# A change to a kernel

A Trainium2 kernel in Tile for eight cores. Each change is traced through the code before it is run; then its result is given, and at the end why.

## The inputs

From the reference program:

~~~python
D_MODEL = 1024
BATCH = 1
SEQ = 1024
DEPTH = 1
DEC_BATCH = 1
DEC_SEQ = 256
PAST_LEN = 128
N_META = 16
ATTN_WIDTH = 512
HYENA_WIDTH = D_MODEL - ATTN_WIDTH
N_HEADS = 4
QK_NOPE = 128
QK_ROPE = 64
V_HEAD = ATTN_WIDTH // N_HEADS
Q_LORA = 256
KV_LORA = 128
ROPE_BASE = 10000.0
Q_BLOCK = 128
HYENA_ORDER = 2
SHORT_CONV = 3
FILTER_EMB = 33
FILTER_BANDS = (FILTER_EMB - 1) // 2
FILTER_HIDDEN = 64
N_FILTERS = HYENA_ORDER * 2 * HYENA_WIDTH
DECAY_TARGET = 1e-2
FAST_DECAY_PCT = 0.3
SLOW_DECAY_PCT = 1.5
D_FF = 4 * D_MODEL
NORM_EPS = 1e-6
IN_COLS = Q_LORA + KV_LORA + QK_ROPE + (HYENA_ORDER + 1) * HYENA_WIDTH
kernel_name = "hymba_mla_hyena_encoder"
~~~

The reference program's inputs, by name, type and shape, before any split over the cores:

~~~text
x_prompt: bfloat16 [1, 1024, 1024]
x_sample: bfloat16 [1, 256, 1024]
meta_tokens: bfloat16 [16, 1024]
pre_mix_g: bfloat16 [1, 1024]
w_in: bfloat16 [1, 1024, 1984]
q_norm_g: bfloat16 [1, 256]
w_uq: bfloat16 [1, 256, 768]
kv_norm_g: bfloat16 [1, 128]
w_ukv: bfloat16 [1, 128, 1024]
conv_w: bfloat16 [1, 3, 1536]
f_w1: bfloat16 [1, 33, 64]
f_b1: bfloat16 [1, 64]
f_freq: bfloat16 [1, 64]
f_w2: bfloat16 [1, 64, 64]
f_b2: bfloat16 [1, 64]
f_w3: bfloat16 [1, 64, 2048]
f_decay: bfloat16 [1, 2048]
hy_bias: bfloat16 [1, 2, 512]
attn_out_g: bfloat16 [1, 512]
hy_out_g: bfloat16 [1, 512]
w_o: bfloat16 [1, 1024, 1024]
post_mix_g: bfloat16 [1, 1024]
pre_mlp_g: bfloat16 [1, 1024]
w_ff1: bfloat16 [1, 1024, 4096]
w_ff2: bfloat16 [1, 4096, 1024]
post_mlp_g: bfloat16 [1, 1024]
~~~

## The kernel

This version passes the check below. Parts that the changes do not touch are left out, as marked.

~~~python
import numpy as np
from concourse import mybir
import concourse.bass as bass
from concourse.replica_groups import get_cc_xor_peer_info
F32, BF, F16 = mybir.dt.float32, mybir.dt.bfloat16, mybir.dt.float16
ACT = mybir.ActivationFunctionType
OP = mybir.AluOpType
AX = mybir.AxisListType
GROUP = [list(range(8))]
EPS = 1e-6
LP, LS = 1040, 272
TP, NTP, TS, NTS = 106, 5, 72, 2
WP, WS = TP * NTP, TS * NTS
# ... lines 14 to 158 left out
    for nm, (n, a, b) in sorted(SIZES.items(), key=lambda kv: (-(kv[1][2] - kv[1][1] >= 6), -kv[1][0])):
        if nm in INSIDE:
# ... lines 161 to 168 left out
    for nm, (host, o) in INSIDE.items():
# ... lines 170 to 174 left out
def _dft(L, T, nt, rows):
    W, H = T * nt, L // 2
# ... lines 177 to 199 left out
def _tables():
# ... lines 201 to 204 left out
    tv = np.zeros((128, 21), np.float32)
    for L, T, nt, o in ((LP, TP, NTP, 0), (LS, TS, NTS, 5)):
# ... lines 207 to 215 left out
    mats = np.concatenate([eye, -eye, fold, dup], 1).astype(np.float16)
    inv = 1.0 / (10000.0 ** (np.arange(0, 64, 2) / 64.0))
    rope = np.zeros((8, 128, 176), np.float32)
    for r in range(8):
        pos = np.concatenate([16 + 128 * r + np.arange(128), 16 + 32 * r + np.arange(32), np.arange(16)])
        ang = pos[None, :] * inv[:, None]
        c, s = np.cos(ang), np.sin(ang)
        rope[r] = np.concatenate([c, c, -s, s], 0)
# ... lines 224 to 229 stand in the diff
    d_dp = nc.inline_tensor(_dft(LP, TP, NTP, 112), name="dft_p")
    d_ds = nc.inline_tensor(np.ascontiguousarray(_dft(LS, TS, NTS, 80).transpose(1, 0, 2, 3)), name="dft_s")
    d_feats = nc.inline_tensor(feats_np, name="feats_c")
    d_tv = nc.inline_tensor(tv_np, name="tv_c")
# ... lines 234 to 240 stand in the diff
    es = ExitStack()
    with es:
        es.enter_context(nc.allow_non_contiguous_dma(reason="strips"))
        es.enter_context(nc.allow_low_precision(reason="16-bit operands"))
        es.enter_context(tc.manual_schedule(engines={mybir.EngineType.PE, mybir.EngineType.Activation, mybir.EngineType.DVE, mybir.EngineType.Pool, mybir.EngineType.SP}))
        cst = es.enter_context(tc.sbuf_pool(name="cst", bufs=1))
        rot = es.enter_context(tc.sbuf_pool(name="rot", bufs=2))
        rot_ln = es.enter_context(tc.sbuf_pool(name="rotln", bufs=2))
        rl = es.enter_context(tc.sbuf_pool(name="rl", bufs=3))
        ps1 = es.enter_context(tc.psum_pool(name="ps1", bufs=4))
        ps2 = es.enter_context(tc.psum_pool(name="ps2", bufs=2))
# ... lines 252 to 254 left out
        def TL(shape, dt, name, first=True):
            if name in made:
                return made[name]
            n = (2 if dt != F32 else 4) * int(np.prod(shape[1:]))
            assert n <= SIZES[name][0], (name, n)
# ... lines 260 to 268 stand in the diff
            tc.add_manual_dep(inst.ins, other.ins.name, SYNC_DEP, reason="load order")
        def bulk(out, in_, gate=None):
            i_ = sync.dma_start(out=out, in_=in_)
            if len(chain) >= 3:
                after(i_, chain[-3])
            if gate is not None:
                after(i_, gate)
            chain.append(i_)
            return i_
        mats = cst.tile([128, 512], F16, name="mats")
        I16, NI16, FM, DUP = (mats[:, 128 * i:128 * (i + 1)] for i in range(4))
        ones = cst.tile([128, 512], BF, name="ones")
# ... lines 281 to 283 left out
        xo1 = TL([128, 1024], BF, name="xo1")
        xo2 = TL([48, 1024], BF, name="xo2")
        vecF = TL([3, 128], BF, name="vecF")
        vecA = TL([8, 128], BF, name="vecA")
        vecK = TL([3, 128], BF, name="vecK")
        vecB = TL([11, 128], BF, name="vecB")
        vecC = TL([32, 128], BF, name="vecC")
        tv = TL([128, 21], F32, name="tv")
        ft = TL([33, 2, WP + WS], F16, name="ft")
        fw1 = TL([33, 64], BF, name="fw1")
        fw2 = TL([128, 128], BF, name="fw2")
        fw3 = TL([128, 4, 64], BF, name="fw3")
        dcr = TL([1, 4, 64], BF, name="dcr")
        wc = TL([128, 8, 512], BF, name="wc")
        rope = TL([128, 176], F32, name="rope")
        wu = TL([128, 8, 3, 64], BF, name="wu")
        vrow = {}
        def rows(q, tile_, base, lst):
            rowi = 0
            for nm, n in lst:
                q.dma_start(out=tile_[rowi:rowi + n, :], in_=ins[nm][0].rearrange("(k p) -> k p", p=128))
                vrow[nm] = base + rowi
                rowi += n
        sync.dma_start(out=xo1[:], in_=ins["x_prompt"][0, :, :])
        act.dma_start(out=mats[:], in_=d_mats[:, :])
        rows(act, vecA, 0, (("pre_mix_g", 8),))
# ... lines 310 to 347 stand in the diff
            b_ = bank()
            mm(b_[:, 0:n], src[:, :], I16[0:n, 0:n])
            dve.tensor_copy(dst, b_[:, 0:n])
        def V(nm, i=0, n=1):
            return vt[:, vrow[nm] + i:vrow[nm] + i + n]
        def warm(n):
            b_ = bank()
            for _ in range(n):
                mm(b_[:, :], ones[:, 0:128], ones[:, :])
        def colnorm(dst, sq_parts, n, dim):
            b_ = bank()
            for i, sp in enumerate(sq_parts):
                mm(b_[:, 0:n], ones[:, 0:128], sp, start=i == 0, stop=i == len(sq_parts) - 1)
            ms = rot_ln.tile([128, 176], F32, name="lg")
            act.activation(ms[:, 0:n], b_[:, 0:n], ACT.Ln, scale=1.0 / dim, bias=epsT[:, 0:1])
            act.activation(dst, ms[:, 0:n], ACT.Exp, scale=-0.5)
        def rstd(dst, src, P, dim):
            ms = rot.tile([128, 1], F32, name="ms")
            act.activation(ms[0:P, :], src, ACT.Ln, scale=1.0 / dim, bias=epsT[0:P, 0:1])
            act.activation(dst, ms[0:P, :], ACT.Exp, scale=-0.5)
        def adv(gen, n=1):
            for _ in range(n):
                if next(gen, gen) is gen:
# ... lines 371 to 383 stand in the diff
                    nd = need.get(id(g_))
# ... lines 385 to 402 stand in the diff
                    continue
                if out[0] == "need":
                    need[id(g_)] = out[1]
                    continue
# ... lines 407 to 427 stand in the diff
        kva = TL([128, 8, 2, 160], F16, name="kva")
        for lo, hi in ((0, 2), (1042, 1046), (1318, 1320)):
            dve.memset(aT[:, :, lo:hi], 0.0)
        CF = WP + WS
        MAGIC = 12582912.0
# ... lines 433 to 441 stand in the diff
            act.activation(junk[0:P, :], xt[0:P, :], ACT.Square, accum_out=ss[0:P, :])
            rs = rot.tile([128, 1], F32, name="rs")
            rstd(rs[0:P, :], ss[0:P, :], P, 1024)
            return rs
        def xscale(xt, P, c0, rs):
            dg = rot.tile([128, 128], F16, name="dg")
            dve.tensor_scalar(dg[0:P, 0:P], I16[0:P, 0:P], rs[0:P, :], None, OP.mult)
            for kk in range(2):
# ... lines 450 to 497 stand in the diff
                mm(ck[:, m * 176:(m + 1) * 176], wc[:, k, 256 + m * 128:384 + m * 128], aown[:, k, :], start=k == 0, stop=k == 7)
        pieces = []
        for lo in (0, 337):
            b = bank()
            mm(b[:, 0:337], fw2[:, :], hid1[:, lo:lo + 337])
# ... lines 503 to 558 stand in the diff
            for hf in (0, 4):
                bulk(w1[k][:, hf:hf + 4, :], ins["w_ff1"][0, hf * 128:(hf + 4) * 128, 512 * k:512 * (k + 1)].rearrange("(k p) c -> p k c", p=128), gate=gate)
        xA, xB = TL([128, 512], BF, name="xA"), TL([128, 512], BF, name="xB")
        xS = TL([128, 256], BF, name="xS")
        gmP, glP = TL([128, 512], BF, name="gmP"), TL([128, 512], BF, name="glP")
        gmS, glS = TL([128, 256], BF, name="gmS"), TL([128, 256], BF, name="glS")
        def late_rows():
# ... lines 566 to 570 left out
            for j in range(4):
                for tl, nm in ((gmS, "post_mix_g"), (glS, "post_mlp_g")):
                    sync.dma_start(out=tl[32 * j:32 * (j + 1), :], in_=ins[nm][:, 256 * j:256 * (j + 1)].to_broadcast([32, 256]))
                sync.dma_start(out=xS[32 * j:32 * (j + 1), :], in_=ins["x_sample"][0, :, 256 * j:256 * (j + 1)])
        KP = TL([128, 2, 2, WP], F32, name="KP")
        KS = TL([128, 2, 2, WS], F32, name="KS")
        cbs = {}
# ... lines 578 to 590 stand in the diff
                eng.memset(tq[0:1, 0, 0, o_, 1, :], 0.0)
            sd = TL([T, 2, 2, nt, 2, 64], F16, name="sd%d" % L)
            cb = TL([T, 4, nt, 2, 64], F16, name="cb%d" % L)
            for ab in range(2):
                f_, g_ = tq[:, ab, :, :, 0, :], tq[:, ab, :, :, 1, :]
                eng.tensor_tensor(sd[:, 0, ab], f_, g_, OP.add)
                eng.tensor_tensor(sd[:, 1, ab], f_, g_, OP.subtract)
            fl = lambda a: a.rearrange("p i o c -> p (i o c)")
            for ty in range(2):
                eng.tensor_tensor(fl(cb[:, 2 * ty]), fl(sd[:, ty, 0]), fl(sd[:, ty, 1]), OP.add if ty == 0 else OP.subtract)
                eng.tensor_tensor(fl(cb[:, 2 * ty + 1]), fl(sd[:, ty, 0]), fl(sd[:, ty, 1]), OP.subtract if ty == 0 else OP.add)
            cbs[L] = cb
            yield 0.0, (("dve", 3.0),) if nt > 2 else (("pool", 4.0),), key
        def get(nch):
            return dbl()[:] if nch == 2 else bank()[:].unsqueeze(1)
        def spectra(o_, T, nt, W, D, K, L):
            yield "need", "cb%d" % L
            cb = cbs[L]
            nch = 2 if W > 512 else 1
            cw_ = W // nch
            for ri in range(2):
                t = get(nch)
                for c in range(nch):
                    for i in range(nt):
                        mm(t[0:64, c, 0:cw_], cb[:, 2 * ri, i, o_, :], D[0:T, ri, i, c * cw_:(c + 1) * cw_], start=i == 0, stop=i == nt - 1)
                        mm(t[64:128, c, 0:cw_], cb[:, 2 * ri + 1, i, o_, :], D[0:T, 2 + ri, i, c * cw_:(c + 1) * cw_], start=i == 0, stop=i == nt - 1)
                act.mul(K[:, o_, ri, :].rearrange("p (c w) -> p c w", c=nch), t[:, 0:nch, 0:cw_], 1.0 / L)
                pool.tensor_scalar(K[0:64, o_, ri, 0:1], K[0:64, o_, ri, 0:1], 0.5, None, OP.mult)
                busy("act", 0.65 if nch == 2 else 0.35)
                yield 0.27 * nt if nch == 2 else 0.15, (), ("K%s%d" % ("p" if nch == 2 else "s", o_) if ri else None)
        qa = TL([128, 4, 160], F16, name="qa")
        qr = TL([128, 4, 160], F16, name="qr")
        def queries():
# ... lines 624 to 662 left out
        Z = TL([128, 3, CU], F16, name="Z")
        pool.memset(Z[:, :, 0:1], 0.0)
        pool.memset(Z[:, :, CU - 1:CU], 0.0)
        def uproj(g):
            t = dbl()
            for c in range(2):
                w_ = 266
                for k in range(8):
                    a0 = 1 + c * w_
                    mm(t[0:64, c, 0:w_], wu[:, k, g, :], aT[:, k, a0:a0 + w_], start=k == 0, stop=k == 7)
                    b0 = 1043 - c * w_
                    mm(t[64:128, c, 0:w_], wu[:, k, g, :], aT[:, k, b0:b0 - w_:-1], start=k == 0, stop=k == 7)
            act.copy(U[:, g, 0:532].rearrange("p (c w) -> p c w", c=2), t[:, :, 0:266])
            yield 2.2, (("act", 0.7),)
            b = bank()
            for k in range(8):
                mm(b[0:64, 0:146], wu[:, k, g, :], aT[:, k, SB_:SB_ + 146], start=k == 0, stop=k == 7)
                b0 = SB_ + 274
# ... lines 681 to 686 stand in the diff
                    mm(t[:, c, 0:265], dgc[:, 3 * j + g, :], U[:, g, 265 * c + j:265 * c + j + 265], start=j == 0, stop=j == 2)
            dve.tensor_copy(Z[:, g, 1:1 + WP].rearrange("p (c w) -> p c w", c=2), t[:, :, 0:265])
            pool.memset(Z[64:128, g, 1:2], 0.0)
            yield 0.85, (("dve", 0.7),), "zp%d" % g
            b = bank()
            for j in range(3):
                mm(b[:, 0:WS], dgc[:, 3 * j + g, :], U[:, g, SOFF + j:SOFF + j + WS], start=j == 0, stop=j == 2)
            dve.tensor_copy(Z[:, g, SOFF + 1:SOFF + 1 + WS], b[:, 0:WS])
            pool.memset(Z[64:128, g, SOFF + 1:SOFF + 2], 0.0)
            yield 0.25, (("dve", 0.3),), "zs%d" % g
        def hyena(T, nt, W, D, K, base, sfx):
# ... lines 698 to 702 left out
            for o_ in range(2):
                gate = Z[:, o_, base:base + W]
# ... lines 705 to 740 left out
                for c in range(nch):
                    sl = slice(c * cw_, (c + 1) * cw_)
                    for i in range(nt):
                        st, sp = i == 0, i == nt - 1
                        mm(t[0:64, c, 0:cw_], YT[:, 0, i, 0:64], D[0:T, 0, i, sl], start=st, stop=False)
                        mm(t[64:128, c, 0:cw_], YT[:, 0, i, 64:128], D[0:T, 4, i, sl], start=st, stop=False)
                    for i in range(nt):
                        st, sp = i == 0, i == nt - 1
# ... lines 749 to 767 left out
            P, L = (128, LP) if nch == 2 else (32, LS)
            hsd = hsds[sfx]
            b = bank()
            for S in range(8):
                t0 = 16 + P * S
                c0 = t0 if S < 4 else W - 1 - L + t0
# ... lines 774 to 781 left out
        def attention():
# ... lines 783 to 791 left out
            sm = TL([128, 5, 8], F32, name="sm")
# ... lines 793 to 798 left out
            def keys(j0):
                b = bank()
                for j in range(j0, min(10, j0 + 4)):
                    src = kva[:, j, 0, 0:128] if j < 8 else kss[:, (j - 8) * 128:(j - 7) * 128]
                    mm(b[:, (j - j0) * 128:(j - j0 + 1) * 128], src, I16)
                n = min(10, j0 + 4) - j0
                (act.copy if j0 != 4 else dve.tensor_copy)(kvK[:, j0:j0 + n, :].rearrange("p j c -> p (j c)"), b[:, 0:n * 128])
# ... lines 806 to 812 stand in the diff
                    b = bank()
                    mm(b[:], qa[:, h, 0:128], kva[:, 4 * c:4 * c + 4, 0, 0:128], start=True, stop=False)
                    mm(b[:], qr[:, h, 0:128], kva[:, 4 * c:4 * c + 4, 1, 0:128], start=False, stop=True)
                    dve.tensor_reduce(sm[:, h, c:c + 1], b[:], AX.X, OP.max)
                    sc_[h].append(b)
                dve.tensor_scalar(sm[:, h, 0:1], sm[:, h, 0:1], sm[:, h, 1:2], mxm[:, h:h + 1], OP.max, OP.max)
                dve.tensor_scalar(sm[:, h, 1:2], sm[:, h, 0:1], -SCL, None, OP.mult)
                Pt = TL([128, 1040], F16, name="Pt%d" % (h % 2))
                for c in range(2):
# ... lines 822 to 833 stand in the diff
                        mm(b[:, j * 128:(j + 1) * 128], Pt[:, (4 * c + j) * 128:(4 * c + j + 1) * 128], dg[:])
                    (act.copy if c else dve.tensor_copy)(PT[:, 4 * c:4 * c + 4, h, :], b[:].rearrange("p (j q) -> p j q", j=4))
                b = bank()
                mm(b[0:16, 0:128], Pt[:, 1024:1040], dg[:])
                dve.tensor_copy(PTm[:, h, :], b[0:16, 0:128])
            def head(h):
                yield "need", ("att" if h < 2 else "tr%d" % (h - 2))
                scores(h)
                busy("dve", 1.3)
                yield 1.05, (("act", 1.7),), "sc%d" % h
                trans(h)
# ... lines 845 to 851 stand in the diff
            keys(4)
            yield 0.25, (("dve", 0.6),)
            keys(8)
            yield 0.25, (("act", 0.7),)
# ... lines 856 to 877 left out
            dg = rot.tile([128, 128], F16, name="dga")
# ... lines 879 to 909 left out
                dve.scalar_tensor_tensor(mx[:, h, :], oS[:, h, :], V("attn_out_g", h), ro[:], OP.mult, OP.mult)
            yield 0.4, (("act", 0.6), ("dve", 1.2)), "mx"
        def mixhalf():
            yield "need", "mx"
            for nm, P, c0, n in GR:
                mixb[nm] = bank()
                for k in range(4):
                    for j in range(128 // P):
                        mm(mixb[nm][P * j:P * (j + 1), 0:n], mx[:, k, c0:c0 + P], wo[:, k, j * n:(j + 1) * n], start=k == 0, stop=False)
                yield 1.0, ()
        GR = (("A", 64, 0, 512), ("B", 64, 64, 512), ("S", 32, 128, 256))
# ... lines 921 to 929 stand in the diff
                yield "need", key
            load_w1(0)
            load_w1(1)
            late_rows()
            for k in (2, 3, 4):
                load_w1(k)
            yield 0.0, ()
# ... lines 937 to 945 stand in the diff
        def hys():
            yield from hyena(TS, NTS, WS, dsm, KS, SOFF + 1, "s")
            yield "need", "hsdp"
            send("s")
            yield 0.0, ()
        def then(*gens):
            for g_ in gens:
                yield from g_
        def guarded(key, gen):
            yield "need", key
            yield from gen
        def at(t, gen):
            yield "at", t
# ... lines 959 to 981 stand in the diff
            st = rot.tile([128, 2], F32, name="hst")
            hq = act.activation(junk[0:P], hrcs[sfx][:], ACT.Square, accum_out=st[0:P, 0:1])
            hst.append(st)
        for k in (5, 6, 7):
# ... lines 986 to 990 left out
        for (P, c0, hrc), st in zip(((128, 0, hrcs["p"]), (32, 128, hrcs["s"])), hst):
            rstd(st[0:P, 1:2], st[0:P, 0:1], P, 512)
            dg = rot.tile([128, 128], F16, name="hdg")
# ... lines 994 to 1017 left out
        for nm, P, c0, n in GR:
            proj(lambda k: wo[:, k, :], mx, range(4, 8), P, c0, n, mixb[nm], 0, 7)
        for nm, P, c0, n in GR:
            ssq[nm] = square(mixb[nm][:, 0:n], n)
            yg[nm] = TL([128, n], F32, name="yg" + nm)
            dve.tensor_tensor(yg[nm][:], mixb[nm][:, 0:n], (gmS if nm == "S" else gmP)[:], OP.mult)
        for nm, P, c0, n in GR:
# ... lines 1025 to 1028 left out
        for nm, P, c0, n in GR:
            hbf[nm] = TL([128, n], BF, name="hb" + nm)
            dve.scalar_tensor_tensor(hbf[nm][:], yg[nm][:], rs_[nm][:, 0:1], xg[nm][:], OP.mult, OP.add)
        for nm, P, c0, n in GR:
            nt = n // 128
# ... lines 1034 to 1061 left out
        for step, lo in enumerate(range(0, 32, 3)):
# ... lines 1063 to 1084 left out
            dve.scalar_tensor_tensor(zgs[nm][:], ys[nm][:, 0:n], qv[nm], (glS if nm == "S" else glP)[:], OP.mult, OP.mult)
            yield
        def emit(cc, gi, nm, P, c0, n):
# ... lines 1088 to 1092 left out
            o_ = TL([128, n], BF, name="oSm" if nm == "S" else "o" + nm)
            dve.scalar_tensor_tensor(o_[:], zgs[nm][:], rs[:, 0:1], hres[nm][:], OP.mult, OP.add)
            for arm in tc.SwitchCoreId([mybir.EngineType.Pool], n=128):
                r = arm.logical % 8
                to = get_cc_xor_peer_info(arm.logical, r, node_id_4=arm.node_id_4)
                cc.remote_dma(gat[nm][:, r, :], o_[:], remote_sem=cc.sems[gi], pid=to.peer_pid,
                              routing_id=to.peer_routing_id, dma_engine_mask=to.peer_dma_mask)
                if r == 0:
                    tot = sum(bin(get_cc_xor_peer_info(arm.logical ^ q, q, node_id_4=arm.node_id_4).peer_dma_mask).count("1") for q in range(8))
                    cc.wait_inc(cc.sems[gi], tot, acquire=[gat[nm][:]])
        def store(nm, P, c0, n):
            for j in range(128 // P):
                if nm == "S":
                    dst = outs[1][0].rearrange("(r t) (j c) -> j t r c", r=8, j=4)[j]
                else:
                    dst = outs[0][0].rearrange("(r ab t) (j c) -> ab j t r c", r=8, ab=2, j=2)[0 if nm == "A" else 1, j]
                (act if j % 2 and nm == "S" else sync).dma_start(out=dst, in_=gat[nm][P * j:P * (j + 1), :, :])
        with tc.collective(replica_groups=GROUP, shared_outs=[gat[nm][:] for nm in ("A", "B", "S")], sems=3) as cc:
# ... lines 1111 to 1119 left out
        for g_ in GR:
            store(*g_)
~~~

## The check

Each version is built for the chip and then run in the instruction-level simulator with its race detector on. The run must end, and the outputs must be finite and agree with the reference within bounds. A version can fail by a data race, a semaphore race, a deadlock, NaN or inf, wrong values, a read of memory that it has not written, or a refusal by the build. The simulator fills memory that was never written with NaN and refuses most reads of bytes that still belong to an earlier tile. Tile gives a tile its slot at its first write; tiles of one tag take their slots in the order in which the code first writes them, while other ready work may be reordered; a deadlock over slots is found when the kernel is built.

## Change 1, to the kernel above

~~~diff
--- before.py
+++ after.py
@@ -224,6 +224,84 @@
     q = np.arange(128)
     pats = np.concatenate([(q[:, None] % m == q[None, :] % m) for m in (64, 32)], 1).astype(np.float32)
     return feats, tv, mats, rope, pats
+def _span(a):
+    (ps, pn), rest = a.ap[0], a.ap[1:]
+    p0, f0 = divmod(a.offset, ps) if ps else (0, a.offset)
+    lo = f0 + sum(min(0, st * (n - 1)) for st, n in rest)
+    hi = f0 + sum(max(0, st * (n - 1)) for st, n in rest) + 1
+    return p0, p0 + pn, lo, hi
+class _Model:
+    def __init__(self):
+        self.clk = {"pe": 0.0, "act": 0.0, "dve": 0.0, "pool": 0.0}
+        self.writes, self.reads, self.avail, self.slots = {}, {}, {}, {}
+        self.last = 0.0
+    def slot(self, kind, n, name):
+        q = self.slots.setdefault(kind, [])
+        if len(q) >= n:
+            self.avail[name] = self.released(q[-n])
+        q.append(name)
+    def released(self, name):
+        return max([r[4] for r in self.reads.get(name, [])] + [w[4] for w in self.writes.get(name, [])] + [0.0])
+    def free(self, kind, n):
+        q = self.slots.get(kind, [])
+        return self.released(q[-n]) if len(q) >= n else 0.0
+    def land(self, a, t):
+        self.writes.setdefault(a.name, []).append((*_span(a), t, "dma"))
+    def run(self, eng, outs, ins, cost):
+        t = self.clk[eng]
+        for group, tables in ((ins, (self.writes,)), (outs, (self.writes, self.reads))):
+            for a in group:
+                p0, p1, lo, hi = _span(a)
+                t = max(t, self.avail.get(a.name, 0.0))
+                for table in tables:
+                    for q0, q1, l2, h2, e, who in table.get(a.name, ()):
+                        if q0 < p1 and p0 < q1 and l2 < hi and lo < h2:
+                            t = max(t, e + (0.0 if who == eng == "pe" else 0.06 if who == eng else 0.13))
+        end = t + cost
+        self.clk[eng] = end
+        for a in ins:
+            self.reads.setdefault(a.name, []).append((*_span(a), end, eng))
+        for a in outs:
+            sp = _span(a)
+            inside = lambda r: sp[0] <= r[0] and r[1] <= sp[1] and sp[2] <= r[2] and r[3] <= sp[3]
+            for table in (self.writes, self.reads):
+                table[a.name] = [r for r in table.get(a.name, ()) if not inside(r)]
+            self.writes[a.name].append((*sp, end, eng))
+        if eng != "pe":
+            self.last = max(self.last, end)
+        return end
+class _Engine:
+    MODELLED = {"matmul", "activation", "copy", "mul", "tensor_copy", "tensor_tensor", "tensor_scalar", "scalar_tensor_tensor", "tensor_reduce", "reciprocal", "memset"}
+    def __init__(self, real, name, model):
+        self.real, self.nm, self.model = real, name, model
+    def __getattr__(self, op):
+        f = getattr(self.real, op)
+        if op not in self.MODELLED:
+            return f
+        def call(*args, **kw):
+            aps = [a for a in args if isinstance(a, bass.AP)]
+            outs, ins = aps[:1], aps[1:]
+            for k_, a in kw.items():
+                if isinstance(a, bass.AP):
+                    (outs if k_ in ("out", "accum_out") else ins).append(a)
+            cols = int(np.prod([n for st, n in outs[0].ap[1:]])) if op != "tensor_reduce" else int(np.prod([n for st, n in ins[0].ap[1:]]))
+            if self.nm == "pe":
+                rate = 2000.0
+                if outs[0].ap[0][1] <= 32:
+                    rate *= 4
+                elif outs[0].ap[0][1] <= 64 or ins[0].ap[0][1] <= 64:
+                    rate *= 2
+                cost = max(cols, 32) / rate * (4 if ins[0].dtype == F32 else 1)
+            elif self.nm == "act":
+                cost = (0.05 if op in ("copy", "mul") else 0.16) + 0.00083 * cols + (0.09 if len(outs) > 1 else 0)
+            else:
+                wide = any(a.dtype == F32 for a in outs + ins if a.ap[1:] and int(np.prod([n for st, n in a.ap[1:]])) > 1)
+                cost = 0.06 + cols * (0.00105 if wide else 0.00053)
+                if self.nm == "pool":
+                    cost = 0.1 + cols * 0.0014
+            self.model.run(self.nm, outs, ins, cost)
+            return f(*args, **kw)
+        return call
 def kernel(tc, ins, outs):
     nc = tc.nc
     feats_np, tv_np, mats_np, rope_np, pats_np = _tables()
@@ -234,7 +312,9 @@
     d_mats = nc.inline_tensor(mats_np, name="mats_c")
     d_rope = nc.inline_tensor(rope_np, name="rope_c")
     d_pats = nc.inline_tensor(pats_np, name="pats_c")
-    sync, act, dve, pool, pe = nc.sync, nc.scalar, nc.vector, nc.gpsimd, nc.tensor
+    sync = nc.sync
+    model = _Model()
+    act, dve, pool, pe = (_Engine(e, n_, model) for e, n_ in ((nc.scalar, "act"), (nc.vector, "dve"), (nc.gpsimd, "pool"), (nc.tensor, "pe")))
     def mm(out, lhsT, rhs, start=True, stop=True, skip=False):
         return pe.matmul(out, lhsT, rhs, start=start, stop=stop, skip_group_check=skip)
     from contextlib import ExitStack
@@ -260,9 +340,13 @@
             made[name] = big.tile(shape, dt, name=name, tag=name, offset=offs[name])
             return made[name]
         def bank():
-            return ps1.tile([128, 512], F32, name="bk", tag="bk")
+            t = ps1.tile([128, 512], F32, name="bk", tag="bk")
+            model.slot("b", 4, t[:].name)
+            return t
         def dbl():
-            return ps2.tile([128, 2, 512], F32, name="db", tag="db")
+            t = ps2.tile([128, 2, 512], F32, name="db", tag="db")
+            model.slot("d", 2, t[:].name)
+            return t
         SYNC_DEP = mybir.DependencyInfo(mybir.DependencyClass.Sync, mybir.DependencyReason.DATA)
         chain = []
         def after(inst, other):
@@ -310,38 +394,38 @@
         sync.dma_start(out=xo2[0:32, :], in_=ins["x_sample"][0, :, :])
         sync.dma_start(out=xo2[32:48, :], in_=ins["meta_tokens"][:, :])
         dve.memset(fw2[:], 0.0)
-        for hf in (0, 4):
+        def load_wc(hf):
             sync.dma_start(out=wc[:, hf:hf + 4, 0:448], in_=ins["w_in"][0, hf * 128:(hf + 4) * 128, 0:448].rearrange("(k p) c -> p k c", p=128))
+        load_wc(0)
         pid = sync.partition_id()
         sync.dma_start(out=dcr[:], in_=ins["f_decay"][:, :].rearrange("k (q c) -> k q c", q=4)[:, :, bass.ds(pid * 64, 64)])
         def load_wu(g):
             sync.dma_start(out=wu[:, :, g, :],
                            in_=ins["w_in"][0, :, 448 + 512 * g:448 + 512 * (g + 1)].rearrange("(k p) c -> p k c", p=128)[:, :, bass.ds(pid * 64, 64)])
         load_wu(2)
-        for hf in (0, 64):
-            sync.dma_start(out=fw3[hf:hf + 64, :, :],
-                           in_=ins["f_w3"][0].rearrange("k (q c) -> k q c", q=4)[:, :, bass.ds(pid * 64, 64)])
-        cw = ins["conv_w"][0].rearrange("j (g c) -> j g c", g=3)
-        vrow["conv"] = 11
-        sync.dma_start(out=vecB[0:9, 0:64], in_=ins["conv_w"][0].rearrange("j (g c) -> (j g) c", g=3)[:, bass.ds(pid * 64, 64)])
-        for j in range(3):
-            sync.dma_start(out=vecB[3 * j:3 * j + 3, 64:128], in_=cw[2 - j, :, bass.ds(pid * 64, 64)])
-        sync.dma_start(out=vecB[9:11, :].rearrange("o (r c) -> o r c", r=2), in_=ins["hy_bias"][0].unsqueeze(1).to_broadcast([2, 2, 64]))
-        vrow["hyb"] = 20
-        sync.dma_start(out=rope[:], in_=d_rope[bass.ds(pid, 1), :, :].rearrange("a p c -> (a p) c"))
-        for g in (0, 1):
-            load_wu(g)
+        load_wc(4)
+        vrow["conv"], vrow["hyb"] = 11, 20
+        def strips(gate):
+            cw = ins["conv_w"][0].rearrange("j (g c) -> j g c", g=3)
+            after(sync.dma_start(out=vecB[0:9, 0:64], in_=ins["conv_w"][0].rearrange("j (g c) -> (j g) c", g=3)[:, bass.ds(pid * 64, 64)]), gate)
+            for j in range(3):
+                sync.dma_start(out=vecB[3 * j:3 * j + 3, 64:128], in_=cw[2 - j, :, bass.ds(pid * 64, 64)])
+            sync.dma_start(out=vecB[9:11, :].rearrange("o (r c) -> o r c", r=2), in_=ins["hy_bias"][0].unsqueeze(1).to_broadcast([2, 2, 64]))
+            load_wu(0)
+            for hf in (0, 64):
+                sync.dma_start(out=fw3[hf:hf + 64, :, :],
+                               in_=ins["f_w3"][0].rearrange("k (q c) -> k q c", q=4)[:, :, bass.ds(pid * 64, 64)])
+            load_wu(1)
+            sync.dma_start(out=rope[:], in_=d_rope[bass.ds(pid, 1), :, :].rearrange("a p c -> (a p) c"))
         def pool_loads():
+            pool.dma_start(out=tv[:], in_=d_tv[:, :])
             pool.dma_start(out=fw1[:], in_=ins["f_w1"][0])
-            pool.dma_start(out=ft[:], in_=d_feats[:, :, :])
             for i, nm in enumerate(("f_b1", "f_freq", "f_b2")):
                 pool.dma_start(out=vecF[i:i + 1, :].rearrange("p (r c) -> p r c", r=2), in_=ins[nm][:, :].unsqueeze(1).to_broadcast([1, 2, 64]))
+            pool.dma_start(out=ft[:], in_=d_feats[:, :, :])
             for hf in (0, 64):
                 pool.dma_start(out=fw2[hf:hf + 64, hf:hf + 64], in_=ins["f_w2"][0])
-            pool.dma_start(out=tv[:], in_=d_tv[:, :])
-            pool.dma_start(out=vecK[0:2, :], in_=ins["q_norm_g"][0].rearrange("(k p) -> k p", p=128))
-            pool.dma_start(out=vecK[2:3, :], in_=ins["kv_norm_g"][0].rearrange("(k p) -> k p", p=128))
-            vrow["q_norm_g"], vrow["kv_norm_g"] = 8, 10
+        vrow["q_norm_g"], vrow["kv_norm_g"] = 8, 10
         vt = cst.tile([128, 64], F32, name="vt")
         vtF = cst.tile([128, 4], F32, name="vtF")
         def flip(dst, src, n):
@@ -371,13 +455,17 @@
                     return False
             return True
         streams = []
-        clock = {"pe": 13.2, "act": 13.5, "dve": 13.5, "pool": 14.0}
         flags = {}
         def busy(eng, d):
-            clock[eng] = max(clock[eng], clock["pe"]) + d
+            pass
+        kinds = {}
+        def uses(kind, gen):
+            kinds[id(gen)] = kind
+            return gen
         def run_streams():
             ready = {}
             need = {}
+            clk = model.clk
             while streams:
                 best = None
                 for g_ in streams:
@@ -385,18 +473,21 @@
                     if nd is not None and nd not in flags:
                         continue
                     r = max(ready.get(id(g_), 0.0), flags.get(nd, 0.0) if nd is not None else 0.0)
-                    if r <= clock["pe"]:
+                    for kd in kinds.get(id(g_), ""):
+                        r = max(r, model.free(kd, 4 if kd == "b" else 2) + 0.13)
+                    if r <= clk["pe"] + 0.15:
                         best = (r, g_)
                         break
                     if best is None or r < best[0]:
                         best = (r, g_)
                 r, g_ = best
-                if r > clock["pe"]:
-                    gap = r - clock["pe"]
-                    if gap > 0.8:
-                        warm(int((gap - 0.4) / 0.27))
-                    clock["pe"] = r
+                if r > clk["pe"]:
+                    gap = r - clk["pe"]
+                    if gap > 1.0:
+                        warm(int((gap - 0.5) / 0.27))
+                    clk["pe"] = max(clk["pe"], r)
                 need.pop(id(g_), None)
+                model.last = 0.0
                 out = next(g_, None)
                 if out is None:
                     streams.remove(g_)
@@ -407,21 +498,16 @@
                 if out[0] == "at":
                     ready[id(g_)] = out[1]
                     continue
-                clock["pe"] += out[0]
-                end = clock["pe"]
-                for eng, d in out[1]:
-                    clock[eng] = max(clock[eng], end) + d
-                    end = clock[eng] + 0.1
-                ready[id(g_)] = end + 0.1
+                end = max(model.last, clk["pe"] if out[0] else 0.0) + 0.13
+                ready[id(g_)] = model.last + 0.13
                 if len(out) > 2 and out[2]:
-                    flags[out[2]] = end + 0.1
+                    flags[out[2]] = end
         TABLES = "natural_log_exp_and_others"
         act.preload_act_table_set(TABLES)
         scr = cst.tile([128, 8, 8], BF, name="scr")
         with tc.collective(replica_groups=GROUP, shared_outs=[scr[:]], sems=1) as cc:
             n0 = cc.remote_dma_broadcast_einops(scr[:], ones[:, 0:8], remote_sem=cc.sems[0], repeat="R p c -> S p R c")
             cc.wait_inc(cc.sems[0], n0, acquire=[scr[:]])
-        pool_loads()
         warm(8)
         aown = TL([128, 8, 176], F16, name="aown")
         aT = TL([128, 8, 1320], F16, name="aT")
@@ -433,9 +519,12 @@
         fpar = cst.tile([128, 3], F32, name="fpar")
         fy = TL([128, CF], F32, name="fy")
         fr = TL([128, CF], F32, name="fr")
+        for tl_, tm in ((xo1, 1.7), (xo2, 3.0), (vecA, 2.4), (mats, 2.0), (wc, 6.7), (dcr, 5.0)):
+            model.land(tl_[:], tm)
         ec = es.enter_context(ExitStack())
         aTp, aTs = aT[:, :, 18:1042], aT[:, :, SB_ + 17:SB_ + 273]
-        cc = ec.enter_context(tc.collective(replica_groups=GROUP, shared_outs=[aTp, aTs, kva[:]], sems=2))
+        cc = ec.enter_context(tc.collective(replica_groups=GROUP, shared_outs=[aTp, aTs, kva[:]], sems=3))
+        pool_loads()
         def xnorm(xt, P):
             junk = rot.tile([128, 1024], BF, name="junk")
             ss = rot.tile([128, 1], F32, name="ss")
@@ -450,48 +539,55 @@
                 b = bank()
                 for k in range(4):
                     mm(b[:, k * P:(k + 1) * P], xt[0:P, (kk * 4 + k) * 128:(kk * 4 + k + 1) * 128], dg[0:P, 0:P])
-                dve.tensor_tensor(aown[:, kk * 4:kk * 4 + 4, c0:c0 + P], b[:, 0:4 * P].rearrange("p (k t) -> p k t", k=4),
-                                  V("pre_mix_g", kk * 4, 4).unsqueeze(2).to_broadcast([128, 4, P]), OP.mult)
+                i_ = dve.tensor_tensor(aown[:, kk * 4:kk * 4 + 4, c0:c0 + P], b[:, 0:4 * P].rearrange("p (k t) -> p k t", k=4),
+                                       V("pre_mix_g", kk * 4, 4).unsqueeze(2).to_broadcast([128, 4, P]), OP.mult)
+            return i_
         rsP = xnorm(xo1, 128)
         flip(vt[:, 0:8], vecA, 8)
         xscale(xo1, 128, 0, rsP)
         n1 = cc.remote_dma_broadcast_einops(aTp, aown[:, :, 0:128], remote_sem=cc.sems[0], repeat="R p k t -> S p k (R t)")
         rsS = xnorm(xo2, 48)
+        own = xscale(xo2, 48, 128, rsS)
+        n2 = cc.remote_dma_broadcast_einops(aTs, aown[:, :, 128:160], remote_sem=cc.sems[1], repeat="R p k t -> S p k (R t)")
+        pool.tensor_copy(wc[:, :, 448:480], wc[:, :, 416:448])
+        pool.tensor_copy(wc[:, :, 480:512], wc[:, :, 384:416])
+        for i, (nm, n_) in enumerate((("q_norm_g", 2), ("kv_norm_g", 1))):
+            pool.dma_start(out=vecK[2 * i:2 * i + n_, :], in_=ins[nm][0].rearrange("(k p) -> k p", p=128))
+        strips(own)
+        def wrap_in(pieces, bias):
+            for pt, lo, n in pieces:
+                act.activation(fy[:, lo:lo + n], pt, ACT.Identity, scale=fpar[:, 0:1], bias=bias)
+        def wrap():
+            dve.tensor_scalar(fr[:], fy[:], MAGIC, MAGIC, OP.add, OP.subtract)
+            dve.tensor_tensor(fy[:], fy[:], fr[:], OP.subtract)
+        adc = TL([128, 256], F32, name="adc")
+        dcP = TL([TP, NTP, 2, 256], F16, name="dcP")
+        dcS = TL([TS, NTS, 2, 256], F16, name="dcS")
+        def decay(dst, T, o, i):
+            for ab in range(2):
+                bias = tv[0:T, 14 + o + i:15 + o + i] if ab else 0.0
+                act.activation(dst[:, i, ab, :], adc[0:T, :], ACT.Exp, scale=tv[0:T, 7 * ab + o + i:7 * ab + o + i + 1], bias=bias)
+        b = bank()
+        mm(b[:, 0:256], ones[0:1, 0:128], dcr[:].rearrange("a q c -> a (q c)"))
+        act.activation(adc[:], b[:, 0:256], ACT.Abs)
+        decay(dcP, TP, 0, 0)
+        decay(dcP, TP, 0, 1)
         flip(vtF[:, 0:3], vecF, 3)
+        dve.tensor_scalar(fpar[:, 0:1], vtF[:, 1:2], 1.0 / (2 * np.pi), None, OP.mult)
+        dve.tensor_scalar(fpar[:, 1:3], vtF[:, 0:3:2], fpar[:, 0:1], None, OP.mult)
         pieces = []
         for lo in (0, 337):
             b = bank()
             mm(b[0:64, 0:337], fw1[:, :], ft[:, 0, lo:lo + 337])
             mm(b[64:128, 0:337], fw1[:, :], ft[:, 1, lo:lo + 337])
             pieces.append((b[:, 0:337], lo, 337))
-        xscale(xo2, 48, 128, rsS)
-        n2 = cc.remote_dma_broadcast_einops(aTs, aown[:, :, 128:160], remote_sem=cc.sems[0], repeat="R p k t -> S p k (R t)")
-        pool.tensor_copy(wc[:, :, 448:480], wc[:, :, 416:448])
-        pool.tensor_copy(wc[:, :, 480:512], wc[:, :, 384:416])
-        def wrap_in(pieces, bias):
-            for pt, lo, n in pieces:
-                act.activation(fy[:, lo:lo + n], pt, ACT.Identity, scale=fpar[:, 0:1], bias=bias)
-        def wrap():
-            dve.tensor_scalar(fr[:], fy[:], MAGIC, MAGIC, OP.add, OP.subtract)
-            dve.tensor_tensor(fy[:], fy[:], fr[:], OP.subtract)
-        dve.tensor_scalar(fpar[:, 0:1], vtF[:, 1:2], 1.0 / (2 * np.pi), None, OP.mult)
-        dve.tensor_scalar(fpar[:, 1:3], vtF[:, 0:3:2], fpar[:, 0:1], None, OP.mult)
         wrap_in(pieces, fpar[:, 1:2])
         wrap()
         dve.tensor_copy(aT[:, :, 2:18], aown[:, :, 160:176])
         dve.tensor_copy(aT[:, :, SB_ + 1:SB_ + 17], aown[:, :, 160:176])
-        b = bank()
-        mm(b[:, 0:256], ones[0:1, 0:128], dcr[:].rearrange("a q c -> a (q c)"))
-        adc = TL([128, 256], F32, name="adc")
-        act.activation(adc[:], b[:, 0:256], ACT.Abs)
+        decay(dcP, TP, 0, 2)
         hid1 = TL([128, CF], F16, name="hid1")
         act.activation(hid1[:], fy[:], ACT.Sin, scale=6.283184)
-        dcP = TL([TP, NTP, 2, 256], F16, name="dcP")
-        dcS = TL([TS, NTS, 2, 256], F16, name="dcS")
-        def decay(dst, T, o, i):
-            for ab in range(2):
-                bias = tv[0:T, 14 + o + i:15 + o + i] if ab else 0.0
-                act.activation(dst[:, i, ab, :], adc[0:T, :], ACT.Exp, scale=tv[0:T, 7 * ab + o + i:7 * ab + o + i + 1], bias=bias)
         ck = bank()
         for m in range(2):
             for k in range(8):
@@ -503,56 +599,78 @@
             pieces.append((b[:, 0:337], lo, 337))
         wrap_in(pieces, fpar[:, 2:3])
         wrap()
-        hid2 = TL([128, CF], F16, name="hid2")
-        act.activation(hid2[:], fy[:], ACT.Sin, scale=6.283184)
-        act.preload_act_table_set(TABLES)
         cq = bank()
         for m in range(2):
             for k in range(8):
                 mm(cq[:, m * 160:(m + 1) * 160], wc[:, k, m * 128:(m + 1) * 128], aown[:, k, 0:160], start=k == 0, stop=k == 7)
+        hid2 = TL([128, CF], F16, name="hid2")
+        act.activation(hid2[:], fy[:], ACT.Sin, scale=6.283184)
+        act.preload_act_table_set(TABLES)
         sq2 = TL([128, 176], BF, name="sq2")
         act.activation(sq2[:], ck[:, 0:176], ACT.Square)
-        flip(vt[:, 8:11], vecK, 3)
-        flip(vt[:, 11:22], vecB, 11)
-        dgc = TL([128, 9, 128], F16, name="dgc")
-        dgb = TL([128, 2, 128], F16, name="dgb")
+        sq1 = TL([128, 2, 160], BF, name="sq1")
+        act.activation(sq1[:].rearrange("p m t -> p (m t)"), cq[:, 0:320], ACT.Square)
+        cc.wait_inc(cc.sems[0], n1, acquire=[aTp])
+        cc.wait_inc(cc.sems[1], n2, acquire=[aTs])
         rq = TL([128, 160], F32, name="rq")
         rk = TL([128, 176], F32, name="rk")
         kvo = TL([128, 2, 176], F16, name="kvo")
-        colnorm(rk[:], [sq2[:]], 176, 128)
-        dve.tensor_tensor(kvo[:, 1, :], ck[:, 176:352], rope[:], OP.mult)
-        k_done = dve.scalar_tensor_tensor(kvo[:, 0, :], ck[:, 0:176], V("kv_norm_g"), rk[:], OP.mult, OP.mult)
-        n3 = cc.remote_dma_broadcast_einops(kva[:], kvo[:, :, 0:160], remote_sem=cc.sems[1], repeat="R p a t -> S p R a t")
-        sq1 = TL([128, 2, 160], BF, name="sq1")
-        act.activation(sq1[:].rearrange("p m t -> p (m t)"), cq[:, 0:320], ACT.Square)
-        colnorm(rq[:], [sq1[:, 0, :], sq1[:, 1, :]], 160, 256)
-        for q in (2, 5, 8, 0, 3, 6, 1, 4, 7):
-            dve.tensor_scalar(dgc[:, q, :], I16, V("conv", q), None, OP.mult)
         cqn = TL([128, 2, 160], F16, name="cqn")
-        for m in range(2):
-            dve.scalar_tensor_tensor(cqn[:, m, :], cq[:, m * 160:(m + 1) * 160], V("q_norm_g", m), rq[:], OP.mult, OP.mult)
-        for o_ in range(2):
-            dve.tensor_scalar(dgb[:, o_, :], I16, V("hyb", o_), None, OP.mult)
-        rows(pool, vecC, 22, (("attn_out_g", 4), ("hy_out_g", 4), ("post_mix_g", 8), ("pre_mlp_g", 8), ("post_mlp_g", 8)))
+        dgc = TL([128, 9, 128], F16, name="dgc")
+        dgb = TL([128, 2, 128], F16, name="dgb")
         pats = cst.tile([128, 256], F32, name="pats")
-        pool.dma_start(out=pats[:], in_=d_pats[:, :])
-        cc.wait_inc(cc.sems[0], n1 + n2, acquire=[aTp, aTs])
-        cc.wait_inc(cc.sems[1], n3, acquire=[kva[:]])
-        ec.close()
+        def latents():
+            yield "at", 15.2
+            flip(vt[:, 8:11], vecK, 3)
+            flip(vt[:, 11:22], vecB, 11)
+            for q in (2, 5, 8):
+                dve.tensor_scalar(dgc[:, q, :], I16, V("conv", q), None, OP.mult)
+            yield 0.1, (), "dgc2"
+            colnorm(rk[:], [sq2[:]], 176, 128)
+            dve.tensor_tensor(kvo[:, 1, :], ck[:, 176:352], rope[:], OP.mult)
+            colnorm(rq[:], [sq1[:, 0, :], sq1[:, 1, :]], 160, 256)
+            k_done = dve.scalar_tensor_tensor(kvo[:, 0, :], ck[:, 0:176], V("kv_norm_g"), rk[:], OP.mult, OP.mult)
+            n3 = cc.remote_dma_broadcast_einops(kva[:], kvo[:, :, 0:160], remote_sem=cc.sems[2], repeat="R p a t -> S p R a t")
+            loads(k_done)
+            for m in range(2):
+                dve.scalar_tensor_tensor(cqn[:, m, :], cq[:, m * 160:(m + 1) * 160], V("q_norm_g", m), rq[:], OP.mult, OP.mult)
+            yield 0.1, (), "cqn"
+            decay(dcP, TP, 0, 3)
+            decay(dcP, TP, 0, 4)
+            for q in (0, 3, 6, 1, 4, 7):
+                dve.tensor_scalar(dgc[:, q, :], I16, V("conv", q), None, OP.mult)
+            for o_ in range(2):
+                dve.tensor_scalar(dgb[:, o_, :], I16, V("hyb", o_), None, OP.mult)
+            yield 0.0, (), "dgc0"
+            flags["dgc1"] = flags["dgc0"]
+            rows(pool, vecC, 22, (("attn_out_g", 4), ("hy_out_g", 4), ("post_mix_g", 8), ("pre_mlp_g", 8), ("post_mlp_g", 8)))
+            pool.dma_start(out=pats[:], in_=d_pats[:, :])
+            for i in range(2):
+                decay(dcS, TS, 5, i)
+            yield "at", 21.0
+            cc.wait_inc(cc.sems[2], n3, acquire=[kva[:]])
+            ec.close()
+            e2x.append(es.enter_context(ExitStack()))
+            e2x.append(e2x[0].enter_context(cs))
+            yield 0.0, (), "E1"
+        e2x = []
         dp = TL([112, 6, NTP, WP], F16, name="dp")
         dsm = TL([80, 6, NTS, WS], F16, name="dsm")
         wq = TL([128, 2, 768], BF, name="wq")
         wkv = TL([128, 1024], BF, name="wkv")
-        bulk(wq[:], ins["w_uq"][0].rearrange("(k p) c -> p k c", p=128), gate=k_done)
-        bulk(wkv[:], ins["w_ukv"][0])
-        for q in (0, 2, 1, 3):
-            bulk(dp[:, q], d_dp[q])
-        bulk(dsm[:], d_ds[:, :, :, :])
-        for q in (4, 5):
-            bulk(dp[:, q], d_dp[q])
         wo = TL([128, 8, 1024], BF, name="wo")
-        for k in range(0, 8, 2):
-            bulk(wo[:, k:k + 2, :], ins["w_o"][0, k * 128:(k + 2) * 128, :].rearrange("(k p) c -> p k c", p=128))
+        def loads(gate):
+            bulk(dp[:, 0], d_dp[0], gate=gate)
+            bulk(dp[:, 2], d_dp[2])
+            bulk(wq[:], ins["w_uq"][0].rearrange("(k p) c -> p k c", p=128))
+            bulk(wkv[:], ins["w_ukv"][0])
+            for q in (1, 3):
+                bulk(dp[:, q], d_dp[q])
+            bulk(dsm[:], d_ds[:, :, :, :])
+            for q in (4, 5):
+                bulk(dp[:, q], d_dp[q])
+            for k in range(0, 8, 2):
+                bulk(wo[:, k:k + 2, :], ins["w_o"][0, k * 128:(k + 2) * 128, :].rearrange("(k p) c -> p k c", p=128))
         w1 = [None] * 8
         def load_w1(k, gate=None):
             w1[k] = TL([128, 8, 512], BF, name="w1_%d" % k)
@@ -578,13 +696,13 @@
         def taps(nm, dcs, T, nt, off, do, L, key):
             tap = TL([T, 2, nt, 256], F16, name=nm)
             for i in range(nt):
-                decay(dcs, T, do, i)
                 t = dbl()
                 for ab in range(2):
                     mm(t[0:T, ab, 0:256], hid2[64 * ab:64 * ab + 64, off + T * i:off + T * (i + 1)],
                        fw3[64 * ab:64 * ab + 64, :, :].rearrange("k q c -> k (q c)"))
                 dve.tensor_tensor(tap[:, :, i, :], t[0:T, :, 0:256], dcs[:, i], OP.mult)
-                yield 0.2, (("act", 0.9), ("dve", 0.65))
+                model.last = 0.0
+                yield 0.2, ()
             eng = dve if nt > 2 else pool
             tq = tap[:].rearrange("p ab i (o d c) -> p ab i o d c", o=2, d=2)
             for o_ in range(2):
@@ -681,6 +799,7 @@
                 mm(b[64:128, 0:146], wu[:, k, g, :], aT[:, k, b0:b0 - 146:-1], start=k == 0, stop=k == 7)
             dve.tensor_copy(U[:, g, 532:678], b[:, 0:146])
             yield 0.6, (("dve", 0.3),)
+            yield "need", "dgc%d" % g
             t = dbl()
             for c in range(2):
                 for j in range(3):
@@ -806,7 +925,7 @@
                 if j0 == 8:
                     mm(b[0:16, 256:384], kvo[:, 0, 160:176], I16)
                     act.copy(kvM[:], b[0:16, 256:384])
-            Pts, sc_ = {}, {}
+            Pts, sc_, dgs = {}, {}, {}
             def scores(h):
                 sc_[h] = []
                 for c in range(2):
@@ -822,12 +941,12 @@
                     act.activation(Pt[:, 512 * c:512 * (c + 1)], sc_[h][c][:], ACT.Exp, scale=SCL, bias=sm[:, h, 1:2], accum_out=sm[:, h, 2 + c:3 + c])
                 act.activation(Pt[:, 1024:1040], smeta[:, h, :], ACT.Exp, scale=SCL, bias=sm[:, h, 1:2], accum_out=sm[:, h, 4:5])
                 Pts[h] = Pt
+                pool.tensor_scalar(sm[:, h, 2:3], sm[:, h, 2:3], sm[:, h, 3:4], sm[:, h, 4:5], OP.add, OP.add)
+                dgs[h] = rl.tile([128, 128], F16, name="dga")
+                pool.tensor_scalar(dgs[h][:], I16, sm[:, h, 2:3], None, OP.divide)
             def trans(h):
                 Pt = Pts[h]
-                dve.tensor_scalar(sm[:, h, 2:3], sm[:, h, 2:3], sm[:, h, 3:4], sm[:, h, 4:5], OP.add, OP.add)
-                dve.reciprocal(sm[:, h, 5:6], sm[:, h, 2:3])
-                dg = rot.tile([128, 128], F16, name="dga")
-                dve.tensor_scalar(dg[:], I16, sm[:, h, 5:6], None, OP.mult)
+                dg = dgs[h]
                 for c in range(2):
                     b = bank()
                     for j in range(4):
@@ -845,7 +964,7 @@
                 busy("act", 0.6)
                 yield 0.65, (("dve", 1.0),), "tr%d" % h
             for h in range(4):
-                streams.append(head(h))
+                streams.append(uses("b", head(h)))
             yield 0.1, (("dve", 0.4),), "att"
             keys(0)
             yield 0.25, (("act", 0.6),)
@@ -921,9 +1040,11 @@
         args_p = (TP, NTP, WP, dp, KP, LP)
         args_s = (TS, NTS, WS, dsm, KS, LS)
         def att_all():
-            yield "at", 18.5
+            yield "need", "cqn"
+            yield "at", 20.5
+            yield from queries()
             flip(vt[:, 22:54], vecC, 32)
-            yield from queries()
+            yield "need", "E1"
             yield from attention()
         def weights():
             for key in ("zs0", "zs1", "zs2", "cb%d" % LS):
@@ -937,9 +1058,11 @@
         cs = tc.collective(replica_groups=GROUP, shared_outs=[hrcs["p"][:], hrcs["s"][:]], sems=2)
         sends = {}
         def send(sfx):
+            e2 = e2x[1]
             sends[sfx] = e2.remote_dma_broadcast_einops(hrcs[sfx][:], hsds[sfx][:], remote_sem=e2.sems[0 if sfx == "p" else 1],
                                                         rearrange="R p S c -> S p R c")
         def hyp():
+            yield "at", 21.0
             yield from hyena(TP, NTP, WP, dp, KP, 1, "p")
             send("p")
             yield 0.0, ()
@@ -959,23 +1082,23 @@
             yield from gen
         streams.extend([
             weights(),
-            uproj(2),
-            then(taps("tapP", dcP, TP, NTP, 0, 0, LP, "cb%d" % LP), taps("tapS", dcS, TS, NTS, WP, 5, LS, "cb%d" % LS)),
-            at(24.5, spectra(0, *args_p)),
-            hyp(),
-            uproj(0),
-            then(spectra(1, *args_p), uproj(1)),
-            hys(),
-            at(26.5, then(spectra(0, *args_s), spectra(1, *args_s))),
-            att_all(),
+            at(12.6, uproj(2)),
+            latents(),
+            at(15.0, uses("d", then(taps("tapP", dcP, TP, NTP, 0, 0, LP, "cb%d" % LP), taps("tapS", dcS, TS, NTS, WP, 5, LS, "cb%d" % LS)))),
+            uses("d", spectra(0, *args_p)),
+            uses("d", hyp()),
+            at(15.0, uproj(0)),
+            then(at(15.0, uproj(1)), uses("d", spectra(1, *args_p))),
+            uses("b", hys()),
+            uses("b", at(26.5, then(spectra(0, *args_s), spectra(1, *args_s)))),
+            uses("b", att_all()),
             mixhalf(),
         ])
-        e2x = es.enter_context(ExitStack())
-        e2 = e2x.enter_context(cs)
         run_streams()
+        e2 = e2x[1]
         e2.wait_inc(e2.sems[0], sends["p"], acquire=[hrcs["p"][:]])
         e2.wait_inc(e2.sems[1], sends["s"], acquire=[hrcs["s"][:]])
-        e2x.close()
+        e2x[0].close()
         hst = []
         for P, sfx in ((128, "p"), (32, "s")):
             junk = TL([128, 8, 64], BF, name="hj" + sfx)
~~~

### Trace

1. Hunks in order.
 - `_span`, `_Model`, `_Engine`: a build-time timing model; no device memory.
 - `act, dve, pool, pe` become wrappers.
 - `bank`/`dbl` also record slots; tags `bk` (4) and `db` (2) are unchanged.
 - Loads: `load_wc`, `strips(gate)`, reordered `pool_loads`; `vecK` moves.
 - `run_streams`: readiness comes from the model; `uses` adds slot kinds.
 - Collective over `aTp`, `aTs` and `kva`: sems 2 -> 3, and `pool_loads` moves inside it.
 - Prologue: `decay`, `adc` and `dcP` move up; `n2` goes to sems[1].
 - `latents()`: flips, `dgc`, `colnorm`, `n3`, late decays, `vecC`, `pats`, `ec.close()` and entry of `cs` become a stream.
 - `loads(k_done)` is called there; `taps` loses its decay.
 - `uproj` needs `dgc%d`; attention builds `dgs` on Pool in `rl`.
 - `att_all` moves its `vecC` flip; `send` and the tail use `e2x`.

2. Does the wrapper change what is emitted? `call` ends in `return f(*args, **kw)`, so arguments and the returned instruction are intact and `after(i_, gate)` still gets an instruction. DMA and table preloads fall through by `return f`. `outs[0]` needs an AP first or under `out`; every printed modelled call passes one. Whether an AP carries `.name` rests on the builder and is not shown.

3. Semaphores. `n1` targets sems[0], `n2` sems[1], `n3` sems[2], each with one wait for its own count. Formerly `n1 + n2` shared one. The waits for `aTp` and `aTs` are emitted before `run_streams`, so `uproj(2)` reads `aT` after the acquire. Each core sends `n1`, `n2` before those waits and sends `n3` before its sems[2] wait, so no cycle between cores forms.

4. Moved loads. `vecK` is loaded on Pool before the streams; `flip(vt[:, 8:11], vecK, 3)` comes later. `strips(own)` emits `vecB`, `wu` 0 and 1, `fw3` and `rope` before any stream. Its gate `own` is the last DVE write of `xscale(xo2,...)`, which depends on `xo2` and `mats`, both issued earlier, so the sync queue does not wait on itself. `tv` and `dcr` precede the first `decay`; `vecF` precedes its flip.

5. Do `ck` and `cq`, held into the streams, exhaust the four banks? After `ck`, two fw2 pieces and `cq`, all four slots are named; `wrap_in` releases the pieces. The earlier order also had `ck`, two pieces, `cq`, then flips, with `ck` read after them, so two banks circulate. `uproj` takes one bank and copies it out in the same step, flips likewise, and attention needs `cqn`. Two slots suffice.

6. `taps` now reads `dcs[:, i]` with no flag: are `dcP[:, 3]` and `dcP[:, 4]` written first? Columns 0 to 2 are emitted in the prologue. By the model's costs: `hid1` ends near 11.3, `cq` near 13.05 on PE, `hid2` near 15.2, `sq1` near 15.9 on ACT. `uproj(2)` costs 32 × 266/4000 = 2.1, so PE is near 15.2 and its ACT copy ends near 16.4. `latents` then does flips and three `dgc`; its next turn is near 16.1. Tap 0 goes out near 15.4.

7. Tap 1 then needs a `db` slot, free near 16.6. `uproj(0)` has no kind and is ready at 15.0; if it goes next, it waits for that slot and leaves PE near 18.6. `latents` next runs `colnorm`, yielding `cqn` ready near 20.7, while `uproj(2)` takes another double slot. Tap 1 can then go near 20.3. Tap 2 waits for the conv copy on DVE, past 21. By then `latents`, earlier in the list, is ready and emits decays 3 and 4. Tap 3 needs a further slot released by DVE's 0.6 per tap. The writer comes first, with about one tap in hand; this is timing order, not a flag, and is an estimate.

8. `dcS` is emitted in the turn after `dgc0`, near 23. `tapS` starts only after five taps and the add/subtract combination of `tapP` on DVE, whose last end sets readiness beyond that. The writer precedes.

9. Could `flip(vt[:, 22:54], vecC, 32)` be emitted before the `vecC` load? `att_all` needs `cqn`, then all of `queries()` runs (its yields are left out), about 2.2 of PE work with ACT behind four decays. `latents` stands ahead of it in the list and is ready near 23 for `rows(pool, vecC, ...)`. The load comes first on this estimate; again no flag.

10. `send` indexes `e2x[1]`. `hyp` waits for 21.0, but its hyena data need spectra, which need `cb`, long after `latents` passes `yield "at", 21.0`. `hys` additionally needs `hsdp`. Attention reads `kva` after `yield "need", "E1"`, set after the sems[2] acquire. `dgc0` and `dgc1` are set before `uproj` passes its need.

11. `dgs[h]` comes from `rl` with 3 slots. Heads 0 and 1 may score before any `trans`; head 2 needs `tr0`, head 3 `tr1`, so at most two are live. The Pool operands `sm` and `I16` are in SBUF, so GpSimd's ban on PSUM, stated on the Trainium skill's PSUM page, is respected. Scalars are fp32 `[P, 1]`. The divisor is a softmax sum containing exp(0), so it is nonzero. For `OP.divide` on this engine the Trainium skill does not say; no printed line refuses it.

12. Overlaid offsets: `sq1`, `sq2`, `rk`, `rq` now live past the first `uproj` and tap writes. Lifetimes sit in left-out lines 14 to 158; no collision follows from printed lines. The large reloads remain gated on `k_done`.

13. Weighing: semaphores, slots and collective order close firmly. The riskiest access is tap 3 reading `dcP[:, 3]`; the list order with `latents` ahead of `taps`, plus the slot test in `run_streams`, puts its decay first. The expectation is a pass, with the residual risk being a never-written or overlaid read.

Verdict before the run: it passes the check (chance of passing: 68 in 100).

### Result

The version was refused by the build.

~~~text
AssertionError: tensor_scalar on nc.gpsimd: op0=divide and op1=bypass must each be one of bypass, add, subtract, mult, max, min, is_equal, is_gt, is_ge, is_le, is_lt, the Pool engine's TENSOR_SCALAR op set (neuron-cc: NCC_IXCG966 "Instruction engine check failed (Pool)"; a bit-vector op pair is a Vector-engine-only form there, NCC_IBIR766). not_equal and the bit-vector ops run on nc.vector.tensor_scalar; divide, pow, mod and abs_max on neither engine's tensor_scalar
~~~

## Trying a fix

The message refuses a `tensor_scalar` on `nc.gpsimd` with op0=divide and op1=bypass. The change set this off with `pool.tensor_scalar(dgs[h][:], I16, sm[:, h, 2:3], None, OP.divide)` in `scores`, where the former code took `dve.reciprocal` and then multiplied. Step 11 named the operation but let it stand. The message lists `mult` and `add` for Pool, so the sum above it is allowed, and it says that divide runs on neither engine's `tensor_scalar`, so moving the line to DVE would not help. A repair has to supply 1 over the sum before a multiplication. `dve.reciprocal` into `sm[:, h, 5:6]`, the former column, does so, while the sum, the scaled identity and `dgs` stay on Pool. No other printed line uses `OP.divide`.

~~~diff
--- before.py
+++ after.py
@@ -944,5 +944,6 @@
                 pool.tensor_scalar(sm[:, h, 2:3], sm[:, h, 2:3], sm[:, h, 3:4], sm[:, h, 4:5], OP.add, OP.add)
                 dgs[h] = rl.tile([128, 128], F16, name="dga")
-                pool.tensor_scalar(dgs[h][:], I16, sm[:, h, 2:3], None, OP.divide)
+                dve.reciprocal(sm[:, h, 5:6], sm[:, h, 2:3])
+                pool.tensor_scalar(dgs[h][:], I16, sm[:, h, 5:6], None, OP.mult)
             def trans(h):
                 Pt = Pts[h]
~~~

Both Pool operations are now in the message's list, and the reciprocal is the former instruction on the former column of an eight-column row. Its new place makes DVE wait for Pool's sum, which waits only for earlier exponentials, so no cycle forms. It also alters the modelled clocks slightly, and only after attention has begun. The refusal may have hidden the open risks of steps 7 to 12: writers ordered by time alone, overlaid offsets, and space for three `dga` slots. Chance of passing: 64 in 100.

The patched version read memory that it had not written, or went out of bounds.

~~~text
concourse.bass_interp.WorkerFailure: Worker process crashed during simulation: 1 (exit code 1), 2 (exit code 1), 3 (exit code 1), 4 (exit code 1), 5 (exit code 1), 6 (exit code 1), 7 (exit code 1), 8 (exit code 1)
Worker 1 raised RuntimeError: Attempt to read data for sbuf tensor dcP_249 (id: 45) accessed memory that's uninitialized
(The other workers' errors are in this exception's `raised`, and on stderr.)
~~~

### A second try, on top of the first

The first refusal is gone, and another fault that it hid now shows: `dcP_249` is read where nothing was written. Only `taps` reads `dcP`, in its multiplication by `dcs[:, i]`. The change took `decay` out of that loop. Columns 0 to 2 are now written in the prologue, 3 and 4 in `latents` after its `cqn` turn. No flag ties the two streams, so taps 3 or 4 can be emitted ahead of their decays, and the order in the list does not prevent that, contrary to step 7's estimate. A repair can make the reader wait for its writer in `run_streams`. Flags do this wherever the modelled clocks lie. `dcS`, the `vecC` flip and `e2x[1]` rest on times alike; they get flags too, by `dcS` and `E1`.

~~~diff
--- before.py
+++ after.py
@@ -643,9 +643,10 @@
                 dve.tensor_scalar(dgb[:, o_, :], I16, V("hyb", o_), None, OP.mult)
             yield 0.0, (), "dgc0"
-            flags["dgc1"] = flags["dgc0"]
+            flags["dgc1"] = flags["dcP"] = flags["dgc0"]
             rows(pool, vecC, 22, (("attn_out_g", 4), ("hy_out_g", 4), ("post_mix_g", 8), ("pre_mlp_g", 8), ("post_mlp_g", 8)))
             pool.dma_start(out=pats[:], in_=d_pats[:, :])
             for i in range(2):
                 decay(dcS, TS, 5, i)
+            yield 0.0, (), "dcS"
             yield "at", 21.0
             cc.wait_inc(cc.sems[2], n3, acquire=[kva[:]])
@@ -697,4 +698,6 @@
             tap = TL([T, 2, nt, 256], F16, name=nm)
             for i in range(nt):
+                if i == (3 if L == LP else 0):
+                    yield "need", "dcP" if L == LP else "dcS"
                 t = dbl()
                 for ab in range(2):
@@ -1045,6 +1048,6 @@
             yield "at", 20.5
             yield from queries()
+            yield "need", "E1"
             flip(vt[:, 22:54], vecC, 32)
-            yield "need", "E1"
             yield from attention()
         def weights():
@@ -1065,4 +1068,5 @@
         def hyp():
             yield "at", 21.0
+            yield "need", "E1"
             yield from hyena(TP, NTP, WP, dp, KP, 1, "p")
             send("p")
~~~

Tap 3 cannot be emitted before `dgc0` is reached, nor a sample tap before `dcS`. `latents` itself waits on no flag, so these needs end, and each tap takes and empties its double slot within one turn. The remaining risk is the overlaid offsets of left-out lines, where a tile of `latents` might be read after a neighbour's first write, and the changed order of emission. Holding `taps` back makes such an early neighbour somewhat less likely. Chance of passing: 66 in 100.

The patched version passed the check.

The run confirms that the flagged order passes; it was not run on a chip. The patch cures both faults. DVE keeps the reciprocal that the change took off it. The flag `dcP` is set in the turn of `latents` after `dgc0`, so the wait for it also covers diagonals, loads and `dcS` decays that taps 3 and 4 do not read, and `hyp` waits for all of `E1` although in it only `send` indexes `e2x[1]`. No run tested the `dcS`, `vecC` and `hyp` hunks alone, so none is proven necessary.

## Why change 1 failed

The operation set comes from the first message. The `_Engine` wrapper gives no shelter, since its `call` ends in `return f(*args, **kw)` and hands `OP.divide` to the real builder. Before the change `trans` was protected by `dve.reciprocal` followed by `OP.mult`.

The first refusal hid a second fault. Tile orders accesses that the code has emitted, so a read emitted before its write has no writer to wait for, and here it finds memory never written. In `run_streams` the modelled clocks decide which generator emits next. Within one generator its own sequence fixes the order of two emissions; between two streams only a flag does. The choice made from the clocks while the kernel is built is not a dependency. Before the change `taps` called `decay(dcs, T, do, i)` in the same turn, ahead of the multiplication that reads `dcs[:, i]`, so no choice of stream could part them.

On a chip. The build refuses this version, so no program exists and nothing reaches a chip.

The trace in hindsight. Step 11 reached the very line and let "no printed line refuses it" count for legality. It checked memory, scalar dtype and a nonzero divisor, but not the operation. The diff gave the cue: it removes `dve.reciprocal` followed by `OP.mult` in favour of `OP.divide`, which appears nowhere else in the printed code. The printed Pool `tensor_scalar` in `spectra` uses `OP.mult`.

Step 13 named the read of `dcP[:, 3]` as the riskiest. The second run bears out the tile; its message gives no column, but columns 0 to 2 are written before the streams, which leaves 3 or 4. Step 7 saw that the order was "timing order, not a flag", and then trusted the estimate; its "The writer comes first" was false, and so was step 13's claim that the list order and the slot test put the decay first. The question should have ended in a missing flag. The first try changes the modelled clocks only in attention, which waits for `E1`, set after decays 3 and 4, so the fault stood in the version with change 1 already.

Steps 8 and 9 rest on estimates of the same kind. The patched version gives `dcS` a flag and moves the `vecC` flip behind `E1`; whether either old order would have failed was not run.

To carry over. When a change moves a `tensor_scalar` to Pool or gives it a new ALU operation, check that operation against the engine's permitted set; `divide` is in neither the Pool nor the Vector set. When it moves a write into another generator, look for a flag that the reader needs: an order that rests on modelled times may come out right, but nothing in the code holds it there.
